# Regrouping the token-major transposes and the conv-cache transposes at the head of the delta step on the tensor engine

A Trainium2 kernel in raw Bass, reviewed for correctness before it was run.

## The reference

~~~python
import jax, jax.numpy as jnp
from jax import lax
import numpy as np
D_MODEL = 2048
BATCH = 1
SEQ = 256
DEPTH = 2
DEC_BATCH = 8
DEC_SEQ = 8
PAST_LEN = 2048
PAGE_SIZE = 128
N_MIXERS = 2
N_DELTA_LAYERS = (DEPTH + 1) // N_MIXERS
N_POOL_LAYERS = DEPTH // N_MIXERS
EXPAND = 2
D_INNER = EXPAND * D_MODEL
HEAD_DIM = 128
N_QK_HEADS = D_MODEL // HEAD_DIM
N_V_HEADS = D_INNER // HEAD_DIM
QK_DIM = N_QK_HEADS * HEAD_DIM
CONV_WIDTH = 4
CONV_DIM = 2 * QK_DIM + D_INNER
DELTA_IN_DIM = CONV_DIM + D_INNER + 2 * N_V_HEADS
CHUNK = 64
POOL_WINDOWS = (2, 4, 8, 16)
N_POOL_GROUPS = len(POOL_WINDOWS)
POOL_GROUP_DIM = D_INNER // N_POOL_GROUPS
POOL_BUF = max(POOL_WINDOWS) - 1
NORM_EPS = 1e-6
kernel_name = 'hybrid_gated_delta_pool_decoder_step'
def rmsnorm(x, w):
    xf = x.astype(jnp.float32)
    y = xf * lax.rsqrt(jnp.mean(xf * xf, axis=-1, keepdims=True) + NORM_EPS)
    return (y * w.astype(jnp.float32)).astype(x.dtype)
def l2norm(x):
    return x * lax.rsqrt(jnp.sum(x * x, axis=-1, keepdims=True) + NORM_EPS)
def causal_conv(x, buf, w):
    t = x.shape[1]
    xp = jnp.concatenate([buf.astype(x.dtype), x], axis=1)
    y = w[0] * xp[:, 0:t]
    for j in range(1, CONV_WIDTH):
        y = y + w[j] * xp[:, j:j + t]
    return jax.nn.silu(y), xp[:, -(CONV_WIDTH - 1):].astype(buf.dtype)
def _to_chunks(a, n, c):
    b, t = a.shape[:2]
    a = jnp.pad(a, [(0, 0), (0, n * c - t)] + [(0, 0)] * (a.ndim - 2))
    a = a.reshape((b, n, c) + a.shape[2:])
    return jnp.transpose(a, (1, 0, 3, 2) + tuple(range(4, a.ndim)))
def gated_delta_rule(q, k, v, g, beta, s0):
    b, t, h, _ = q.shape
    dv = v.shape[-1]
    c = min(CHUNK, t)
    n = -(-t // c)
    q, k, v = _to_chunks(q, n, c), _to_chunks(k, n, c), _to_chunks(v, n, c)
    g, beta = _to_chunks(g, n, c), _to_chunks(beta, n, c)
    gc = jnp.cumsum(g, axis=-1)
    diff = gc[..., :, None] - gc[..., None, :]
    incl = jnp.tril(jnp.ones((c, c), dtype=bool))
    strict = jnp.tril(jnp.ones((c, c), dtype=bool), -1)
    decay_incl = jnp.exp(jnp.where(incl, diff, -jnp.inf))
    decay_strict = jnp.where(strict, decay_incl, 0.0)
    kb = k * beta[..., None]
    lmat = jnp.einsum('nbhcd,nbhed->nbhce', kb, k) * decay_strict
    eye = jnp.eye(c, dtype=jnp.float32)
    tmat = lax.linalg.triangular_solve(lmat + eye, jnp.broadcast_to(eye, lmat.shape),
                                       left_side=True, lower=True, unit_diagonal=True)
    u_base = jnp.einsum('nbhce,nbhef->nbhcf', tmat, v * beta[..., None])
    w_dec = jnp.einsum('nbhce,nbhed->nbhcd', tmat, kb * jnp.exp(gc)[..., None])
    qk = jnp.einsum('nbhcd,nbhed->nbhce', q, k) * decay_incl
    qg = q * jnp.exp(gc)[..., None]
    g_last = gc[..., -1]
    kdec = k * jnp.exp(g_last[..., None] - gc)[..., None]
    def step(s, xs):
        u_b, w_c, qg_c, qk_c, kd_c, gl = xs
        u = u_b - jnp.einsum('bhcd,bhde->bhce', w_c, s)
        o = jnp.einsum('bhcd,bhde->bhce', qg_c, s) + jnp.einsum('bhce,bhef->bhcf', qk_c, u)
        s = s * jnp.exp(gl)[..., None, None] + jnp.einsum('bhcd,bhce->bhde', kd_c, u)
        return s, o
    s_final, o = lax.scan(step, s0, (u_base, w_dec, qg, qk, kdec, g_last))
    o = jnp.transpose(o, (1, 0, 3, 2, 4)).reshape(b, n * c, h, dv)[:, :t]
    return o, s_final
def delta_mixer(h, s0, conv_buf, w_in, conv_w, a_log, dt_bias, o_norm_w, w_out):
    b, t, _ = h.shape
    proj = h @ w_in
    qkv, z, beta_raw, a_raw = jnp.split(
        proj, [CONV_DIM, CONV_DIM + D_INNER, CONV_DIM + D_INNER + N_V_HEADS], axis=-1)
    qkv, conv_new = causal_conv(qkv, conv_buf, conv_w)
    q, k, v = jnp.split(qkv.astype(jnp.float32), [QK_DIM, 2 * QK_DIM], axis=-1)
    rep = N_V_HEADS // N_QK_HEADS
    q = jnp.repeat(l2norm(q.reshape(b, t, N_QK_HEADS, HEAD_DIM)) * (HEAD_DIM ** -0.5), rep, axis=2)
    k = jnp.repeat(l2norm(k.reshape(b, t, N_QK_HEADS, HEAD_DIM)), rep, axis=2)
    v = v.reshape(b, t, N_V_HEADS, HEAD_DIM)
    beta = jax.nn.sigmoid(beta_raw.astype(jnp.float32))
    g = -jnp.exp(a_log.astype(jnp.float32)) * jax.nn.softplus(
        a_raw.astype(jnp.float32) + dt_bias.astype(jnp.float32))
    o, s_new = gated_delta_rule(q, k, v, g, beta, s0.astype(jnp.float32))
    o = rmsnorm(o, o_norm_w) * jax.nn.silu(z.astype(jnp.float32).reshape(b, t, N_V_HEADS, HEAD_DIM))
    out = o.reshape(b, t, D_INNER).astype(h.dtype) @ w_out
    return out, s_new.astype(s0.dtype), conv_new
def pool_mixer(h, buf, start_pos, w_in, w_group, scale, w_out):
    b, t, _ = h.shape
    proj = h @ w_in
    u, z = jnp.split(proj, [D_INNER], axis=-1)
    xp = jnp.concatenate([buf.astype(u.dtype), u], axis=1).astype(jnp.float32)
    cs = jnp.pad(jnp.cumsum(xp, axis=1), ((0, 0), (1, 0), (0, 0)))
    end = cs[:, POOL_BUF + 1:POOL_BUF + 1 + t]
    pos = start_pos + jnp.arange(t, dtype=jnp.int32)
    means = []
    for gi, win in enumerate(POOL_WINDOWS):
        sl = slice(gi * POOL_GROUP_DIM, (gi + 1) * POOL_GROUP_DIM)
        start = cs[:, POOL_BUF + 1 - win:POOL_BUF + 1 - win + t, sl]
        cnt = jnp.minimum(pos + 1, win).astype(jnp.float32)[None, :, None]
        means.append((end[..., sl] - start) / cnt)
    pooled = jnp.concatenate(means, axis=-1) - xp[:, POOL_BUF:]
    mixed = jnp.einsum('btgc,gcd->btgd', pooled.reshape(b, t, N_POOL_GROUPS, POOL_GROUP_DIM),
                       w_group.astype(jnp.float32)).reshape(b, t, D_INNER)
    y = mixed * scale.astype(jnp.float32) * jax.nn.silu(z.astype(jnp.float32))
    out = y.astype(h.dtype) @ w_out
    return out, xp[:, -POOL_BUF:].astype(buf.dtype)
def setup_inputs(seed: int = 0) -> dict:
    key = jax.random.key(seed)
    ks = jax.random.split(key, 20)
    f32 = jnp.float32
    nd, npl = N_DELTA_LAYERS, N_POOL_LAYERS
    dt = jnp.exp(jax.random.uniform(ks[7], (nd, N_V_HEADS), f32, np.log(1e-3), np.log(1e-1)))
    return {
        'x_prompt': jax.random.normal(ks[0], (BATCH, SEQ, D_MODEL), f32),
        'x_sample': jax.random.normal(ks[1], (DEC_BATCH, DEC_SEQ, D_MODEL), f32),
        'state_delta': 0.1 * jax.random.normal(ks[2], (nd, DEC_BATCH, N_V_HEADS, HEAD_DIM, HEAD_DIM), f32),
        'cache_conv': jax.random.normal(ks[3], (nd, DEC_BATCH, CONV_WIDTH - 1, CONV_DIM), f32),
        'cache_pool': jax.random.normal(ks[4], (npl, DEC_BATCH, POOL_BUF, D_INNER), f32),
        'norm_w': 1.0 + 0.02 * jax.random.normal(ks[5], (DEPTH, D_MODEL), f32),
        'final_norm_w': 1.0 + 0.02 * jax.random.normal(ks[6], (D_MODEL,), f32),
        'delta_w_in': jax.random.normal(ks[8], (nd, D_MODEL, DELTA_IN_DIM), f32) * D_MODEL ** -0.5,
        'delta_conv_w': jax.random.normal(ks[9], (nd, CONV_WIDTH, CONV_DIM), f32) * CONV_WIDTH ** -0.5,
        'delta_a_log': jnp.log(jax.random.uniform(ks[10], (nd, N_V_HEADS), f32, 1.0, 16.0)),
        'delta_dt_bias': dt + jnp.log(-jnp.expm1(-dt)),
        'delta_o_norm_w': 1.0 + 0.02 * jax.random.normal(ks[11], (nd, HEAD_DIM), f32),
        'delta_w_out': jax.random.normal(ks[12], (nd, D_INNER, D_MODEL), f32) * D_INNER ** -0.5,
        'pool_w_in': jax.random.normal(ks[13], (npl, D_MODEL, 2 * D_INNER), f32) * D_MODEL ** -0.5,
        'pool_w_group': jax.random.normal(ks[14], (npl, N_POOL_GROUPS, POOL_GROUP_DIM, POOL_GROUP_DIM), f32) * POOL_GROUP_DIM ** -0.5,
        'pool_scale': 1.0 + 0.02 * jax.random.normal(ks[15], (npl, D_INNER), f32),
        'pool_w_out': jax.random.normal(ks[16], (npl, D_INNER, D_MODEL), f32) * D_INNER ** -0.5,
    }
def reference(x_prompt, x_sample, state_delta, cache_conv, cache_pool, norm_w, final_norm_w,
              delta_w_in, delta_conv_w, delta_a_log, delta_dt_bias, delta_o_norm_w, delta_w_out,
              pool_w_in, pool_w_group, pool_scale, pool_w_out):
    bp = x_prompt.shape[0]
    s_zero = jnp.zeros((bp,) + state_delta.shape[2:], state_delta.dtype)
    c_zero = jnp.zeros((bp,) + cache_conv.shape[2:], cache_conv.dtype)
    p_zero = jnp.zeros((bp,) + cache_pool.shape[2:], cache_pool.dtype)
    hp, hs = x_prompt, x_sample
    sd_p, cc_p, cp_p, sd_s, cc_s, cp_s = [], [], [], [], [], []
    for i in range(DEPTH):
        j = i // N_MIXERS
        np_in, ns_in = rmsnorm(hp, norm_w[i]), rmsnorm(hs, norm_w[i])
        if i % N_MIXERS == 0:
            ws = (delta_w_in[j], delta_conv_w[j], delta_a_log[j], delta_dt_bias[j],
                  delta_o_norm_w[j], delta_w_out[j])
            op, sp, cp = delta_mixer(np_in, s_zero, c_zero, *ws)
            os_, ss, cs = delta_mixer(ns_in, state_delta[j], cache_conv[j], *ws)
            sd_p.append(sp); cc_p.append(cp); sd_s.append(ss); cc_s.append(cs)
        else:
            ws = (pool_w_in[j], pool_w_group[j], pool_scale[j], pool_w_out[j])
            op, pp = pool_mixer(np_in, p_zero, 0, *ws)
            os_, ps = pool_mixer(ns_in, cache_pool[j], PAST_LEN, *ws)
            cp_p.append(pp); cp_s.append(ps)
        hp = hp + op
        hs = hs + os_
    y_prompt = rmsnorm(hp, final_norm_w)
    y_sample = rmsnorm(hs, final_norm_w)
    new_state_delta_p = jnp.stack(sd_p)
    new_cache_conv_p = jnp.stack(cc_p)
    new_cache_pool_p = jnp.stack(cp_p)
    new_state_delta_s = jnp.stack(sd_s)
    new_cache_conv_s = jnp.stack(cc_s)
    new_cache_pool_s = jnp.stack(cp_s)
    return (y_prompt, y_sample, new_state_delta_p, new_cache_conv_p, new_cache_pool_p,
            new_state_delta_s, new_cache_conv_s, new_cache_pool_s)
_drawn_inputs = setup_inputs
def setup_inputs(seed=0):
    import zlib
    import numpy as np
    out = dict(_drawn_inputs(seed))
    spreads = {}
    factors = {'final_norm_w': 2.789, 'delta_o_norm_w': 4.822, 'pool_scale': 6.801}
    for name, (base, spread) in spreads.items():
        noise = np.random.default_rng([zlib.crc32(name.encode()), seed]).standard_normal(out[name].shape)
        drawn = base * np.exp(spread * noise) if base else spread * noise
        out[name] = __import__('jax').numpy.asarray(drawn.astype(out[name].dtype))
    for name, factor in factors.items():
        out[name] = (out[name] * factor).astype(out[name].dtype)
    return out
~~~

## The kernel before

This version failed with a data race:

~~~text
PsumBankConflict: PSUM bank conflict (core 0): Activation READ(ps) and the earlier PE WRITE(ps) both use PSUM bank 5, partitions 0-31, and nothing orders them: the earlier instruction is PE instruction #459 and engine Activation is only synchronized with PE instructions through #451. Two engines may not access one 2048-byte PSUM bank within the same 32-partition quadrant at the same time, reads included and whether or not their bytes overlap (here partitions 0-127 on PE and 0-127 on Activation): the bank is one single-ported RAM per partition and the hardware does not arbitrate. On trn2 the NEFF runs to completion and NRT reports TRAINIUM_NC_ERROR_TYPE_PSUM_COLLISION (NRT_EXEC_COMPLETED_WITH_ERR, code 1004), a colliding read can return corrupted data and a colliding Activation or DVE write is mostly dropped; measured for every pairing of a PE write, an Activation read or write and a DVE read or write in one block, clean across quadrants and across banks. Order the two with a semaphore wait, or put them on different banks. (neuron-cc's scheduler fences such pairs, in a pass concourse does not run; Tile serializes the accesses to each PSUM bank.)
Prior Instruction I-5731 :  PE Matmult out=[dt.float32@ps_set+2944:[[4096, 128], [1, 128]]] in=[dt.float32@ident_55_set:[[128, 128], [1, 128]], dt.float32@samp_74_set+256:[[384, 128], [1, 128]]] start_tensor_calc=True stop_tensor_calc=True is_transpose=True tile_size=(128, 128) tile_position=(0, 0) 
[cut]
~~~

Parts that the change does not touch are left out, as marked.

~~~python
import concourse.bass as bass
from concourse import mybir
P = 128
NPT, NSEQ, SLEN = 256, 8, 8
T = NPT + NSEQ * SLEN
DM, DI = 2048, 4096
KT = DM // P
NH = DM // P
QKV = 2 * DM + DI
TAPS = 4
SW = SLEN + TAPS - 1
S_AT = NPT + TAPS - 1
CW = S_AT + NSEQ * SW
CV = CW - (TAPS - 1)
WINDOWS = (2, 4, 8, 16)
NG = len(WINDOWS)
PB = max(WINDOWS) - 1
PSW = SLEN + PB
PS_AT = PB + NPT
PW = PS_AT + NSEQ * PSW
EPS = 1e-6
NEG = -1e30
TILE_LEVELS = 6
S_LEVELS = 3
PK = 4
LEAD = 2
F32, F32R, U8 = mybir.dt.float32, mybir.dt.float32r, mybir.dt.uint8
ALU = mybir.AluOpType
ACT = mybir.ActivationFunctionType
HEADS = 4
OUT_A = HEADS + 12 * NH
POOL = OUT_A + 64
OUT_B = POOL + 40 * NG
EARLY = 6
J_POOL = 16
J_OUT_B = J_POOL + 12 * NG
V_SCALE, V_O = 3 * KT, 5 * KT
GC, NBETA, HBETA, NBE, EGC, DEC = (5 * k for k in range(6))
EGL = 30
def build(nc, x_prompt, x_sample, state_delta, cache_conv, cache_pool, norm_w, final_norm_w, delta_w_in,
# ... lines 41 to 77 left out
    gate = place(a, "gate", [2, T])
    samp = place(a, "samp", [3, P])
    k_tok = place(a, "k_tok", [3, P])
    k_t = place(a, "k_t", [3, P])
# ... lines 82 to 159 left out
    ps = nc.alloc_psum_tensor("ps", [P, 8, 512], F32)
    D0, D1, D2, D3 = (ps[:, n, :] for n in (4, 5, 6, 7))
    ht_dram = nc.dram_tensor("ht_save", (P, KT * T), F32, kind="Internal").ap()
    gc_dram = nc.dram_tensor("gc_rows", (NH * 5, P), F32, kind="Internal").ap()
    sems = {}
    def E(name):
        if name not in sems:
            sems[name] = nc.alloc_semaphore(name)
# ... lines 168 to 172 left out
    ENG = ("pe", "act", "dve", "pool")
# ... lines 174 to 343 left out
    def delta_pool(pool):
# ... lines 345 to 355 left out
        NB = P // SLEN
# ... lines 357 to 449 left out
    def delta_act(act):
# ... lines 451 to 542 left out
        def silus(i):
# ... lines 544 to 549 left out
            for q in range(2):
                sc.activation(samp[:, q, :].rearrange("p (o b s) -> p o b s", o=2, b=NSEQ),
                              sample_cols(q, q + 1).to_broadcast([P, 2, NSEQ, SLEN]), ACT.Copy)
            sc.activation(samp[:, 2, :].rearrange("p (o b s) -> p o b s", o=2, b=NSEQ), sample_cols(2, 4), ACT.Copy
                          ).then_inc(E("samp"), 1)
        def branch_hi(ch):
            sc.activation(xhi[:, 4 * ch:4 * ch + 4, :], branch[:, 4 * ch:4 * ch + 4, :], ACT.Copy).then_inc(E("b_hi"), 1)
        def delta(n, split, cached, store, next_silus, begun):
# ... lines 558 to 562 left out
            for q, bank, before in ((1, D1, 2), (0, D0, 1)):
                act.wait_ge(E("qkv_ps"), n * 3 - before)
                for u in range(3):
                    last = sc.activation(sq_tok[:, q, P * u:P * u + P], bank[:, P * u:P * u + P], ACT.Square,
# ... lines 567 to 577 left out
            for half in range(2):
                last = sc.activation(kq_blocks(1, half), samp[:, 0, 32 * half:32 * half + 32].rearrange("p (b s) -> p b s", s=SLEN),
                                     ACT.Copy)
            last.then_inc(E("kq_m"), 1)
# ... lines 582 to 650 left out
    def delta_dve(dve):
# ... lines 652 to 787 left out
        def delta(n, d, split, conv_next, weights_next, decays_next, silus_next, begun):
# ... lines 789 to 799 left out
            v.tensor_scalar(small[:, 3:6], small[:, 57:60], 4 * EPS, None, ALU.add).then_inc(E("sums"), 1)
            dve.wait_ge(E("qkv_ps"), n * 3)
            v.tensor_tensor(vb[:, 0:4, :], blocks(D2, 4), wide(cur[:, HBETA:HBETA + 4], 4), ALU.mult)
            v.tensor_scalar(vb[:, 4, :], D1[:, 384:512], cur[:, HBETA + 4:HBETA + 5], None, ALU.mult).then_inc(E("vb"), 1)
# ... lines 804 to 843 left out
                    decays_next()
                if k == 3:
                    dve.wait_ge(E("ksqs_ps"), n)
                    dve.wait_ge(E("rqe"), n)
                    v.scalar_tensor_tensor(vb[:, 4, :], D3[:, 256:384], cur[:, NBE + 4:NBE + 5], vb[:, 4, :], ALU.mult, ALU.add
                                           ).then_inc(E("r4"), 1)
                    v.tensor_scalar(o_m[:, 4, :], D3[:, 384:512], small[:, 20:21], None, ALU.mult).then_inc(E("o4"), 1)
            dve.wait_ge(E("y5"), n)
            for h in range(2):
                r = slice(64 * h, 64 * h + 64)
                v.tensor_copy(ym[r, :, 64 * h:64 * h + 64], yc[r, :, :])
            dve.wait_ge(E("lp6"), n)
            v.tensor_copy(p6[0:64, :, :], blocks(D0[0:64, 0:256], 4)).then_inc(E("p6"), 1)
            split(9)
            conv_next(1, 1)
            dve.wait_ge(E("u_sb"), n * 2 - 1)
            v.tensor_tensor(ud[:], u_m[:, 0:2, :], wide(cur[:, DEC:DEC + 4:2], 2), ALU.mult).then_inc(E("ud"), 1)
            dve.wait_ge(E("d_mask"), 2 * n)
            v.tensor_tensor(udm[:], u_m[:, 2:3, :].to_broadcast([P, 4, P]), wide(dmask[:], 4), ALU.mult).then_inc(E("udm"), 1)
            dve.wait_ge(E("au_ps"), n * 2 - 1)
            dve.wait_ge(E("o4"), n)
            v.tensor_scalar(o_m[:, 0:4:2, :], blocks(D2[:, 0:256], 2), small[:, 8:9], None, ALU.mult)
            v.scalar_tensor_tensor(o_m[:, 4, :], D2[:, 256:384], small[:, 10:11], o_m[:, 4, :], ALU.mult, ALU.add
                                   ).then_inc(E("o_c0"), 1)
            dve.wait_ge(E("ksqs1"), n)
            for q in range(2):
                u = 2 * q + 1
                last = v.scalar_tensor_tensor(vb[:, u, :], D1[:, P * q:P * q + P], cur[:, NBE + u:NBE + u + 1], vb[:, u, :],
                                              ALU.mult, ALU.add)
            last.then_inc(E("r1"), 1)
            for q in range(2):
                last = v.tensor_scalar(o_m[:, 2 * q + 1, :], D1[:, 256 + P * q:384 + P * q], small[:, 17 + 2 * q:18 + 2 * q],
                                       None, ALU.mult)
            last.then_inc(E("o1"), 1)
            conv_next(1, 2)
            dve.wait_ge(E("u_sb"), n * 2)
            dve.wait_ge(E("sp_ps"), n * 2 - 1)
            v.tensor_tensor(ud[:], u_m[:, 0:2, :], wide(cur[:, DEC + 1:DEC + 5:2], 2), ALU.mult).then_inc(E("ud"), 1)
            dve.wait_ge(E("au_ps"), n * 2)
            dve.wait_ge(E("o1"), n)
            v.scalar_tensor_tensor(o_m[:, 1:4:2, :], blocks(D0[:, 0:256], 2), small[:, 9:10], o_m[:, 1:4:2, :], ALU.mult, ALU.add
                                   ).then_inc(E("o_all"), 1)
            dve.wait_ge(E("sp_ps"), n * 2)
            for q in range(2):
                last = v.scalar_tensor_tensor(s_p[:, q, :], s_p[:, q, :], cur[:, EGL + 2 + q:EGL + 3 + q],
                                              D1[:, P * q:P * q + P], ALU.mult, ALU.add)
            last.then_inc(E("sp_final"), 1)
            def states(q):
                dve.wait_ge(E("ss_ps"), n)
                h = q % 2
                w = s_s[:, 4 * h:4 * h + 4, q // 2, :]
                v.tensor_tensor(w, blocks((D0, D1, D2, D3)[q], 4), w, ALU.add).then_inc(E("ss_sum"), 1)
            conv_next(1, 3)
            dve.wait_ge(E("osq"), n * 5)
            v.tensor_scalar(small[:, 24:29], small[:, 48:53], 1.0 / P, EPS, ALU.mult, ALU.add).then_inc(E("osum_sb"), 1)
            split(10)
            dve.wait_ge(E("s_scaled"), n)
            states(0)
            states(1)
            dve.wait_ge(E("ro"), n)
            v.tensor_tensor(o_m[:], o_m[:], wide(small[:, 32:37], 5), ALU.mult).then_inc(E("on"), 1)
            states(2)
            states(3)
            silus_next()
            split(11)
            dve.wait_ge(E("ot_ps"), n)
            b = branch[:, bass.ds(d * 2, 2), :]
            v.scalar_tensor_tensor(b[:, :, 0:NPT], blocks(D0, 2), vecs[:, V_O:V_O + 1], gate[:, :, 0:NPT], ALU.mult, ALU.mult)
            v.scalar_tensor_tensor(b[:, :, NPT:T], blocks(D1[:, 0:P], 2), vecs[:, V_O:V_O + 1], gate[:, :, NPT:T],
                                   ALU.mult, ALU.mult).then_inc(E("dve_round"), 1)
        for j in range(8, 12 + LEAD):
            split_lo(dve, HEADS + j, j % 4)
        dve.wait_ge(E("table"), 1)
        conv_weights(0)
        for half in range(2):
            for j in range(TAPS):
                conv(0, half, j)
        silus(0)
        decay_exponents(0)
        v.tensor_copy(small[:, 62:63], ones[:, 0:1]).then_inc(E("dve_round"), 1)
        with dve.Fori(1, NH) as i:
            delta(i, i - 1, lambda j, i=i: split_lo(dve, i * 12 + (HEADS + LEAD + j), (LEAD + j) % 4),
                  lambda half, j, i=i: conv(i, half, j), lambda i=i: conv_weights(i), lambda i=i: decay_exponents(i),
                  lambda i=i: silus(i), lambda: None)
        def early_job(j):
            dve.wait_ge(E("w_used"), OUT_A + 4 * j + 4)
            dve.wait_ge(E("ht_in"), 16)
            tiles = ht[:, 2 * j:2 * j + 2, :]
            v.tensor_tensor(tiles, ps[:, 2 * (j % 2):2 * (j % 2) + 2, 0:T], tiles, ALU.add).then_inc(E(f"free{j % 2}"), 1)
        def out_split(j):
            split_lo(dve, OUT_A + LEAD + j, (LEAD + j) % 4)
            if j in (3, 7):
                early_job(j // 4)
        def out_begun():
            for ch in range(1, 4):
                branch_lo(ch)
        dve.wait_ge(E("z_evac"), NH)
        for pair in range(2):
            v.tensor_copy(small[:, 14 + pair:15 + pair], ones[:, 0:1]).then_inc(E(f"free{pair}"), 1)
        branch_lo(0)
        delta(NH, NH - 1, out_split, lambda half, j: None, lambda: None, lambda: None, lambda: None, out_begun)
        early_job(2)
    def delta_pe(pe):
        mm = nc.tensor.matmul
        tr = nc.tensor.transpose
        def one(out, lhsT, rhs):
            return mm(out, lhsT, rhs, start=True, stop=True)
        pe.wait_ge(E("ident"), 1)
        pe.wait_ge(E("x_in"), 48)
        for k in range(KT):
            if k >= 4:
                pe.wait_ge(E("odd_tiles" if k % 2 else "even_tiles"), (k - 4) // 2 + 1)
            b = ps[:, 4 + k % 4, :]
            tr(b[:, 0:P], xtok[:, 0, P * k:P * k + P], ident[:])
            tr(b[:, P:2 * P], xtok[:, 1, P * k:P * k + P], ident[:])
            tr(b[:, 2 * P:T], xtok[0:64, 2, P * k:P * k + P], ident[0:64, 0:64]).then_inc(E("tiles_t"), 1)
            if k == 3:
                pe.wait_ge(E("rows_in"), 128)
                tr(ps[:, 1, 0:V_O + 1], vrow[0:V_O + 1, :], ident[0:V_O + 1, 0:V_O + 1]).then_inc(E("vecs_ps"), 1)
                for h in range(2):
                    last = tr(ps[:, 2, P * h:P * h + P], crow[:, h, :], ident[:])
                last.then_inc(E("vecs_ps"), 1)
            if k >= 3:
                q = k - 3
                pe.wait_ge(E("sq_odd" if q % 2 else "sq_even"), q // 2 + 1)
                pe.wait_ge(E("consts"), 8)
                mm(ps[:, 0, 0:T], ones[:], sq[:, q % 4, :], start=q == 0, stop=False).then_inc(E("sq_used"), 1)
        for q in range(KT - 3, KT):
            pe.wait_ge(E("sq_odd" if q % 2 else "sq_even"), q // 2 + 1)
            mm(ps[:, 0, 0:T], ones[:], sq[:, q % 4, :], start=False, stop=q == KT - 1).then_inc(E("sq_used"), 1)
        for k in range(KT):
            if k % 4 == 0:
                pe.wait_ge(E("w_lo"), k // 4 + 1)
            pe.wait_ge(E("x_lo"), k + 1)
            w, o = slice(P * (k % 4), P * (k % 4) + P), ps[:, 3, 0:T]
            mm(o, whi[:, k // 4, w], xhi[:, k, :], start=k == 0, stop=False)
            mm(o, whi[:, k // 4, w], xlo[:, k, :], start=False, stop=False)
            last = mm(o, wlo[:, k // 4, w], xhi[:, k, :], start=False, stop=k == KT - 1)
            if k % 4 == 3:
                last.then_inc(E("w_used"), 1)
        pe.wait_ge(E("g_in"), 1)
        for q, c0 in enumerate((0, P, T - P)):
            last = tr(D0[:, P * q:P * q + P], gfeat[:, c0:c0 + P], ident[:])
        last.then_inc(E("g_pe"), 1)
        pe.wait_ge(E("w_used"), 4)
        pe.wait_ge(E("vecs"), 2)
        pe.wait_ge(E("ms"), 1)
        def project(i, at, count):
            for p in range(at, at + count):
                job, k = p // KT, p % KT
                n = i * 12 + (HEADS + p // PK)
                if k == 0 and not isinstance(i, int):
                    pe.wait_ge(E(("z_evac", "v_evac", "qk_evac")[job]), i if job < 2 else i + 1)
                if k == 0 and isinstance(i, int) and job == 2:
                    pe.wait_ge(E("qk_evac"), 1)
                if k % PK == 0:
                    pe.wait_ge(E("w_lo"), n + 1)
                last = k_tile((p // PK) % 4, k % PK, xhi, xlo, k, job % 2, k == 0, k == KT - 1)
                if k % PK == PK - 1:
                    last.then_inc(E("w_used"), 1)
        def cache_in(i):
            for q in range(4):
                last = tr(D0[:, 384 + 24 * q:408 + 24 * q], cc_in[0:24, q, :], ident[0:24, 0:24])
            last.then_inc(E("cc_t"), 1)
        def cache_out(i):
            pe.wait_ge(E("tail"), i + 1)
            pe.wait_ge(E("ident"), 1)
            for q in range(4):
                last = tr(D3[0:27, P * q:P * q + P], tail[:, q, :], ident[:])
            last.then_inc(E("cc_o"), 1)
        pe.wait_ge(E("g_in"), 2)
        pe.wait_ge(E("consts"), 16)
        one(D1[:, 0:64], shift[:], gtail[:]).then_inc(E("g_pe"), 1)
        project(0, 0, 16)
        pe.wait_ge(E("g_vec"), 3)
        for q in range(3):
            one(D2[:, 32 * q:32 * q + 32], (tri_p if q < 2 else tri_s)[:], gg[:, q, :])
        for q in range(3):
            one(D2[:, 96 + 32 * q:128 + 32 * q], (ones if q < 2 else blk_s)[:], gg[:, q, :])
        one(D3[:, 0:256], ones[0:64, :], gsb[0:64, :, :].rearrange("p b h -> p (b h)")).then_inc(E("g_pe"), 1)
        project(0, 16, 8)
        pe.wait_ge(E("g_vec"), 8)
        tr(D1[0:80, 0:P], gct[:], ident[:]).then_inc(E("g_pe"), 1)
        pe.wait_ge(E("g_vec"), 7)
        pe.wait_ge(E("cc_landed"), 48)
        cache_in(0)
        project(0, 24, 12)
        pe.wait_ge(E("cc_evac"), 1)
        cache_out(0)
        project(0, 36, 12)
        pe.wait_ge(E("g_vec"), 9)
        pe.wait_ge(E("cc_out"), 1)
        one(D2[:, 0:1], ident[:], ones[:, 0:1]).then_inc(E("pe_round"), 1)
        def delta(n, fill, cached_landed, cached_in, cached_out, cached_gone):
            fill(4)
            rounds(pe, n)
            cached_landed()
            pe.wait_ge(E("samp"), n)
            tr(D1[:, 0:P], silu[:, 1, 0:P], ident[:])
            tr(D1[:, P:2 * P], silu[:, 1, P:2 * P], ident[:])
            tr(D1[:, 2 * P:3 * P], samp[:, 1, :], ident[:]).then_inc(E("qkv_ps"), 1)
            tr(D0[:, 0:P], silu[:, 0, 0:P], ident[:])
            tr(D0[:, P:2 * P], silu[:, 0, P:2 * P], ident[:])
            tr(D0[:, 2 * P:3 * P], samp[:, 0, :], ident[:]).then_inc(E("qkv_ps"), 1)
            cached_in()
            tr(D1[:, 3 * P:4 * P], samp[:, 2, :], ident[:])
            for u in range(4):
                last = tr(D2[:, P * u:P * u + P], silu[:, 2 + u // 2, P * (u % 2):P * (u % 2) + P], ident[:])
            last.then_inc(E("qkv_ps"), 1)
            fill(8)
            pe.wait_ge(E("k_tok"), n)
            for u in range(3):
                last = tr(D3[:, P * u:P * u + P], k_tok[:, u, :], ident[:])
            last.then_inc(E("kn_ps"), 1)
            fill(2)
            pe.wait_ge(E("k_t"), n)
            pe.wait_ge(E("squares"), n * 2)
            for u in range(3):
                last = one(D0[:, P * u:P * u + P], k_t[:, u, :], k_t[:, u, :])
            last.then_inc(E("kk_ps"), 1)
            pe.wait_ge(E("vb"), n)
            for u in range(3):
                q = silu[:, 0, P * u:P * u + P] if u < 2 else samp[:, 0, :]
                last = one(D2[:, P * u:P * u + P], k_t[:, u, :], q)
            last.then_inc(E("qk_ps"), 1)
            fill(4)
            def turned(dst0, dst1, src, name, samples):
                for u in range(5 if samples else 4):
                    o = dst0[:, P * u:P * u + P] if u < 4 else dst1[:, 0:P]
                    last = tr(o, src[:, u, :], ident[:])
                last.then_inc(E(name), 1)
            G = (slice(0, 64), slice(64, P))
            pe.wait_ge(E("ident"), 1)
            pe.wait_ge(E("x0"), n)
            for u in range(5):
                for h, r in enumerate(G):
                    last = one(D1[r, 64 * u:64 * u + 64], x0[r, u, :], ident[r, 64 * h:64 * h + 64])
            last.then_inc(E("xt"), 1)
            fill(1)
            for k in range(1, TILE_LEVELS):
                units = 5 if k < S_LEVELS else 4
                pe.wait_ge(E("ident"), 1)
                pe.wait_ge(E(f"y{k - 1}"), n)
                for u in range(units):
                    for h, r in enumerate(G):
                        last = one(D0[r, 32 * u:32 * u + 32].rearrange("p (j b) -> p j b", b=1 << k),
                                   lmat[r, u, 64 * h:64 * h + 64], half_block(yc[r, u, :], k, 1))
                last.then_inc(E(f"lp{k}"), 1)
                fill((3, 3, 3, 4, 2)[k - 1])
                if k == 2:
                    pe.wait_ge(E("kq_m"), n)
                    pe.wait_ge(E("state_landed"), n * 32)
                    for m in range(2):
                        for b in range(4):
                            for j in range(4):
                                h, q = j % 2, j // 2
                                at = (2 * m + h) * P + 32 * b
                                last = mm(D3[32 * j:32 * j + 32, 256 + P * m:384 + P * m], kq_m[:, at:at + 32],
                                          s_s[:, 4 * h + b, q, :], start=b == 0, stop=b == 3)
                    last.then_inc(E("ksqs_ps"), 1)
                x = x0 if k == 1 else xc
                pe.wait_ge(E("ident"), 1)
                pe.wait_ge(E(f"p{k}"), n)
                for u in range(units):
                    for r in G:
                        if k == 1:
                            last = one(D1[r, 64 * u:64 * u + 64], x[r, u, :], pc[r, 0, u, :])
                        else:
                            last = one(D1[r, 32 * u:32 * u + 32].rearrange("p (j b) -> p j b", b=1 << k),
                                       x[r, u, :], half_block(pc[r, k - 1, u, :], k, 1))
                last.then_inc(E("lxt"), 1)
                for u in range(units):
                    for r in G:
                        if k == 1:
                            last = one(D2[r, 64 * u:64 * u + 64], pc[r, 0, u, :], x[r, u, :])
                        else:
                            last = one(D2[r, 32 * u:32 * u + 32].rearrange("p (j b) -> p j b", b=1 << k),
                                       pc[r, k - 1, u, :], half_block(x[r, u, :], k, 0))
                last.then_inc(E("lx"), 1)
            pe.wait_ge(E("ident"), 1)
            pe.wait_ge(E("y5"), n)
            for u in range(4):
                last = one(D0[0:64, 64 * u:64 * u + 64], lmat[64:P, u, 0:64], yc[64:P, u, :])
            last.then_inc(E("lp6"), 1)
            fill(1)
            pe.wait_ge(E("ident"), 1)
            pe.wait_ge(E("p6"), n)
            for u in range(4):
                last = one(D1[0:64, 64 * u:64 * u + 64], xc[0:64, u, :], p6[0:64, u, :])
            last.then_inc(E("xt6"), 1)
            fill(1)
            pe.wait_ge(E("y6"), n)
            pe.wait_ge(E("r4"), n)
            for q, u in enumerate((0, 2, 4)):
                last = one(D1[:, P * q:P * q + P], ym[:, u, :], vb[:, u, :])
            last.then_inc(E("u_ps"), 1)
            fill(1)
            pe.wait_ge(E("u_sb"), n * 2 - 1)
            for q, u in enumerate((0, 2, 4)):
                last = one(D2[:, P * q:P * q + P], a_t[:, u, :], u_m[:, q, :])
            last.then_inc(E("au_ps"), 1)
            pe.wait_ge(E("ud"), n * 2 - 1)
            one(D0[:, 0:256], k_tok[:, 0, :], ud[:].rearrange("p v c -> p (v c)")).then_inc(E("sp_ps"), 1)
            fill(1)
            pe.wait_ge(E("s0"), n)
            sp2 = s_p[:].rearrange("p v c -> p (v c)")
            one(D1[:, 0:256], k_t[:, 1, :], sp2)
            one(D1[:, 256:512], silu[:, 0, P:2 * P], sp2).then_inc(E("ksqs1"), 1)
            cached_out()
            fill(1)
            pe.wait_ge(E("r1"), n)
            pe.wait_ge(E("o_c0"), n)
            for q, u in enumerate((1, 3)):
                last = one(D2[:, P * q:P * q + P], ym[:, u, :], vb[:, u, :])
            last.then_inc(E("u_ps"), 1)
            fill(1)
            pe.wait_ge(E("u_sb"), n * 2)
            for q, u in enumerate((1, 3)):
                last = one(D0[:, P * q:P * q + P], a_t[:, u, :], u_m[:, q, :])
            last.then_inc(E("au_ps"), 1)
            pe.wait_ge(E("ud"), n * 2)
            pe.wait_ge(E("o1"), n)
            one(D1[:, 0:256], k_tok[:, 1, :], ud[:].rearrange("p v c -> p (v c)")).then_inc(E("sp_ps"), 1)
            fill(3)
            cached_gone()
            pe.wait_ge(E("udm"), n)
            pe.wait_ge(E("o_all"), n)
            pe.wait_ge(E("sp_final"), n)
            for j, bank in enumerate((D0, D1, D2, D3)):
                r = slice(32 * j, 32 * j + 32)
                last = one(bank, k_tok[r, 2, :], udm[r, :, :].rearrange("p b c -> p (b c)"))
            last.then_inc(E("ss_ps"), 1)
            fill(5)
            pe.wait_ge(E("on"), n)
            pe.wait_ge(E("ss_sum"), n * 4 - 2)
            turned(D0, D1, o_m, "ot_ps", True)
            one(D1[:, 256:257], ident[:], ones[:, 0:1]).then_inc(E("pe_round"), 1)
            fill(None)
        def beside(i):
            at = [0]
            def fill(count):
                count = 48 - at[0] if count is None else count
                project(i, at[0], count)
                at[0] += count
            return fill
        with pe.Fori(1, NH) as i:
            fill = beside(i)
            def cached_landed(i=i):
                pe.wait_ge(E("cc_landed"), i * 48 + 48)
            def cached_in(i=i):
                cache_in(i)
            def cached_out(i=i):
                pe.wait_ge(E("cc_evac"), i + 1)
                cache_out(i)
            def cached_gone(i=i):
                pe.wait_ge(E("cc_out"), i + 1)
            delta(i, fill, cached_landed, cached_in, cached_out, cached_gone)
        def beside_last():
            at = [0]
            def fill(count):
                count = 48 - at[0] if count is None else count
                for p in range(at[0], at[0] + count):
                    job, k = p // KT, p % KT
                    if k == 0:
                        pe.wait_ge(E(f"free{job % 2}"), job // 2 + 1)
                    if k % PK == 0:
                        pe.wait_ge(E("w_lo"), OUT_A + p // PK + 1)
                        pe.wait_ge(E("b_lo"), k // PK + 1)
                    last = k_tile((p // PK) % 4, k % PK, xhi, xlo, k, job % 2, k == 0, k == KT - 1)
                    if k % PK == PK - 1:
                        last.then_inc(E("w_used"), 1)
                at[0] += count
            return fill
        delta(NH, beside_last(), lambda: None, lambda: None, lambda: None, lambda: None)
    def norm_root(act, r):
        act.wait_ge(E("ms"), r + 1)
        nc.scalar.activation(rb2[:], rb2[:], ACT.Sqrt).then_inc(E("rms"), 1)
    def norm_scale(dve, r):
        dve.wait_ge(E("ssum"), r)
        nc.vector.tensor_scalar(rb2[:], D0[:, 0:T], 1.0 / DM, EPS, ALU.mult, ALU.add).then_inc(E("ms"), 1)
        dve.wait_ge(E("rms"), r + 1)
        nc.vector.reciprocal(rb2[:], rb2[:]).then_inc(E("rinv"), 1)
        dve.wait_ge(E("rinv"), r + 1)
    def out_sp(sp, r, first, w3):
        for half in range(2):
            with sp.Fori((4, 0)[half] if r == 1 else 1 - half, 8) as j:
                for pc in range(4):
                    load(sp, j * 4 + (first + 32 * half + pc), pc, one_block(pc, w3, KT * half + PK * pc, j * 256))
        if r == 1:
            for pc in range(4):
                load(sp, first + 64 + pc, pc, one_block(pc, pw_in, PK * pc, 0))
        else:
            for ch in range(4):
                c = slice(512 * ch, 512 * ch + 512)
                sp.wait_ge(E("y_tiles"), 4 * ch + 4)
                for g_ in range(2):
                    sp.dma_start(y_prompt[0, P * g_:P * g_ + P, c], ytok[:, g_, c]).then_inc(E("rows_out"), 16)
                sp.dma_start(y_sample.rearrange("b s c -> (b s) c")[:, c], ytok[0:64, 2, c]).then_inc(E("rows_out"), 16)
            sp.wait_ge(E("rows_out"), 12 * 16)
            sp.wait_ge(E("cc_dma"), 96 * NH)
            sp.wait_ge(E("delta_out"), 48 * NH + 16)
            sp.wait_ge(E("cp_dma"), 32 * NH + 16)
    def out_pool(pool, r):
        for j in range(1, 7):
            pool.wait_ge(E("sqp"), 8 * (r - 1) + j + 1)
            if j > 1:
# ... lines 1250 to 1621 left out
_INS = ("x_prompt", "x_sample", "state_delta", "cache_conv", "cache_pool", "norm_w", "final_norm_w", "delta_w_in",
        "delta_conv_w", "delta_a_log", "delta_dt_bias", "delta_o_norm_w", "delta_w_out", "pool_w_in", "pool_w_group",
        "pool_scale", "pool_w_out")
_OUTS = ((1, NPT, DM), (NSEQ, SLEN, DM), (1, 1, 2 * NH, P, P), (1, 1, TAPS - 1, QKV), (1, 1, PB, DI),
         (1, NSEQ, 2 * NH, P, P), (1, NSEQ, TAPS - 1, QKV), (1, NSEQ, PB, DI))
def kernel(**inputs):
# ... lines 1628 to 1633 left out
    for name in _INS:
        a = _np.ascontiguousarray(inputs[name])
        arrays[f"in_{name}_dram"] = a
        args.append(nc.dram_tensor(f"in_{name}_dram", a.shape, _mybir.dt.from_np(a.dtype), kind="ExternalInput").ap())
    for i, shape in enumerate(_OUTS):
        args.append(nc.dram_tensor(f"out_{i}_dram", shape, _mybir.dt.float32, kind="ExternalOutput").ap())
# ... lines 1640 to 1643 left out
~~~

## The change

At the start of each delta step the tensor engine turns the key, query and value tiles into token-major form in PSUM banks D1, D0 and D2, and signals each bank with one `qkv_ps` increment. The change gathers every write to a bank ahead of that bank's increment. The sample-value transpose into `D1[:, 3P:4P]` joins the key group, and the conv-cache transposes into `D0[:, 384:480]` go before the last query transpose. A reader that has waited for its bank's increment then finds the tensor engine finished with that bank, while the semaphore counts stay the same.

~~~diff
--- before.py
+++ after.py
@@ -1040,14 +1040,14 @@
             cached_landed()
             pe.wait_ge(E("samp"), n)
             tr(D1[:, 0:P], silu[:, 1, 0:P], ident[:])
             tr(D1[:, P:2 * P], silu[:, 1, P:2 * P], ident[:])
-            tr(D1[:, 2 * P:3 * P], samp[:, 1, :], ident[:]).then_inc(E("qkv_ps"), 1)
+            tr(D1[:, 2 * P:3 * P], samp[:, 1, :], ident[:])
+            tr(D1[:, 3 * P:4 * P], samp[:, 2, :], ident[:]).then_inc(E("qkv_ps"), 1)
             tr(D0[:, 0:P], silu[:, 0, 0:P], ident[:])
             tr(D0[:, P:2 * P], silu[:, 0, P:2 * P], ident[:])
+            cached_in()
             tr(D0[:, 2 * P:3 * P], samp[:, 0, :], ident[:]).then_inc(E("qkv_ps"), 1)
-            cached_in()
-            tr(D1[:, 3 * P:4 * P], samp[:, 2, :], ident[:])
             for u in range(4):
                 last = tr(D2[:, P * u:P * u + P], silu[:, 2 + u // 2, P * (u % 2):P * (u % 2) + P], ident[:])
             last.then_inc(E("qkv_ps"), 1)
             fill(8)
~~~

## The check

The check is the build for the chip, then a run in the instruction-level simulator with its race detector on. The run must end, and the outputs must be finite and agree with the reference within bounds. The ways it can end:

A. it passes
B. a data race: two accesses to the same memory (SBUF, PSUM or DRAM) that nothing orders, a PSUM bank conflict among them
C. a semaphore race: a wait that different increments can meet, or an increment or clear that is not ordered with a wait and can change what the wait sees
D. deadlock or hang: instructions wait on each other for ever, whether the build finds the cycle, the simulator stops, or the run times out
E. NaN or inf turns up in an output or on the way
F. wrong values: finite, but they differ from the reference by more than the check allows
G. a read of memory that was never written or still holds another tile's data, or an access out of bounds
H. the build refuses the kernel: no space, an operand or instruction that the hardware rules do not allow, or a check of the builder such as low-precision accumulation
I. the chip stops the program with an error

## The review, before the run

**The reported conflict (D1, bank 5).** ACT waits `qkv_ps >= n*3 - 2` and squares `D1[:, 0:384]`. Previously PE wrote `D1[:, 384:512]` eight instructions after that increment. All four D1 transposes now precede it, and the increment sits on the last one. This pair is closed.

**D0 (bank 4).** The old order had the same fault here: `cached_in()` wrote `D0[:, 384:480]` after the D0 increment that ACT's query squares wait for. It now precedes the increment.

The cost is that `cc_t` fires before the last D0 transpose. A reader that waited only for `cc_t` would now conflict with that transpose. The `cached` callback belongs to ACT's `delta`, and DVE's `delta` takes no such argument. If ACT runs it after the squares, it has already passed `qkv_ps >= 3n - 1`. That body is not shown, so some doubt stays.

**Counts.** `qkv_ps` still rises three per trip, against waits of 3n-2, 3n-1 and 3n. `cc_t` still rises once per `cache_in`. The moved instructions contain no wait, so no new cycle can form. In the last delta `cached_in` is empty and the D0 increment still fires.

**Operands.** `samp[:, 2, :]` is written by the ACT instruction that carries `samp`, and PE waits `samp >= n` first. `cc_in` is covered by `cached_landed()`, which still comes earlier. Columns 0:384 and 384:480 of D0 are disjoint. These transposes do not accumulate, so the order within a bank does not alter values.

**DVE's read of `D1[:, 384:512]`.** It follows `qkv_ps >= 3n` and the `sums` instruction. The latter consumes ACT's accumulated squares, so ACT's squares of D1 are over by then.

**Middle of the step.**
- `kk_ps` into D0 waits `squares >= 2n` and `k_t`.
- `qk_ps` into D2 waits `vb`.
- `cache_out` into D3 follows `ud`, which DVE issues after its `o4` read of D3.
- The second `u_ps` into D2 waits `o_c0`, and the second `sp_ps` into D1 waits `o1`.
- `ss_ps` over all four banks waits `o_all` and `sp_final`, with `cached_gone` for D3.
- `turned` into D0 and D1 waits `ss_sum >= 4n - 2`, so states 0 and 1 have been read.

**End of the step: least trust.** The last write of `turned(D0, D1, o_m, "ot_ps", True)` goes to `D1[:, 0:P]` and raises `ot_ps`. The very next PE instruction is `one(D1[:, 256:257], ident[:], ones[:, 0:1]).then_inc(E("pe_round"), 1)`. It writes column 256 of bank 5 on all 128 partitions, with no wait before it.

DVE does `dve.wait_ge(E("ot_ps"), n)`, reads D0, then reads `blocks(D1[:, 0:P], 2)` for the sample half of `branch`. Its knowledge of PE ends at the transpose that raised `ot_ps`, one instruction short of the `one`. `pe_round` cannot help: the prologue raises it to 1, and step n raises it to n+1 only with this same `one`. DVE next meets that value through `rounds`, in the following step.

So a PE write and a DVE read of bank 5, partitions 0-127, are unordered. This is the same pattern as the reported fault: a write into a bank after the increment that released it. Disjoint columns are no defence. The Trainium skill's page "PSUM — Partial Sum Buffer" says that two engines on one bank and quadrant collide even at different addresses, and asks for ordering by bank.

The detector judges by ordering, so it should report this in whichever order the pair executes. The earlier run stopped near the head of the delta step, before this place. The pair recurs on every trip, so the first should be enough. Moving the `one` ahead of the `ot_ps` increment, or into a bank with no reader then, would close it.

**Build and numerics.** Shapes and dtypes are unchanged, and nothing new is read uninitialised.

Chances: A 8%, B 86%, C 1%, D 1%, E 1%, F 2%, G 0.5%, H 0.5%, I 0%.

Forecast: B

## The result

The version failed with a data race.

~~~text
PsumBankConflict: PSUM bank conflict (core 0): DVE READ(ps) and the earlier PE WRITE(ps) both use PSUM bank 5, partitions 0-31, and nothing orders them: the earlier instruction is PE instruction #946 and engine DVE is only synchronized with PE instructions through #945. Two engines may not access one 2048-byte PSUM bank within the same 32-partition quadrant at the same time, reads included and whether or not their bytes overlap (here partitions 0-127 on PE and 0-127 on DVE): the bank is one single-ported RAM per partition and the hardware does not arbitrate. On trn2 the NEFF runs to completion and NRT reports TRAINIUM_NC_ERROR_TYPE_PSUM_COLLISION (NRT_EXEC_COMPLETED_WITH_ERR, code 1004), a colliding read can return corrupted data and a colliding Activation or DVE write is mostly dropped; measured for every pairing of a PE write, an Activation read or write and a DVE read or write in one block, clean across quadrants and across banks. Order the two with a semaphore wait, or put them on different banks. (neuron-cc's scheduler fences such pairs, in a pass concourse does not run; Tile serializes the accesses to each PSUM bank.)
Prior Instruction I-6316 :  PE Matmult out=[dt.float32@ps_set+2816:[[4096, 128], [1, 1]]] in=[dt.float32@ones_56_set:[[128, 128], [1, 1]], dt.float32@ident_55_set:[[128, 128], [1, 128]]] start_tensor_calc=True stop_tensor_calc=True tile_size=(128, 128) tile_position=(0, 0)  update:S[pe_round]++1
Current Instruction I-4056 : DVE TensorScalarPtr out=[dt.float32@branch_54_set:R[DVE_tmp_4054][[10240, 128], [320, 2], [1, 64]]] in=[dt.float32@ps_set+2560:[[4096, 128], [1, 128]], dt.float32@vecs_62_set+80:[[96, 128], [1, 1]], dt.float32@gate_73_set+256:[[640, 128], [320, 2], [1, 64]]] op0=AluOpType.mult reverse0=False op1=AluOpType.mult reverse1=False apply_transpose=False is_tensor_scalar_addr=False is_scalar_tensor_tensor=True is_tensor_tensor_scan=False negate_second_output=False  update:S[dve_round]++1
~~~

## The repair

A later version passed the same check. Against the failing version:

~~~diff
--- before.py
+++ after.py
@@ -900,19 +900,19 @@
             dve.wait_ge(E("s_scaled"), n)
             states(0)
             states(1)
             dve.wait_ge(E("ro"), n)
             v.tensor_tensor(o_m[:], o_m[:], wide(small[:, 32:37], 5), ALU.mult).then_inc(E("on"), 1)
             states(2)
             states(3)
             silus_next()
             split(11)
-            dve.wait_ge(E("ot_ps"), n)
+            dve.wait_ge(E("pe_round"), n + 1)
             b = branch[:, bass.ds(d * 2, 2), :]
             v.scalar_tensor_tensor(b[:, :, 0:NPT], blocks(D0, 2), vecs[:, V_O:V_O + 1], gate[:, :, 0:NPT], ALU.mult, ALU.mult)
             v.scalar_tensor_tensor(b[:, :, NPT:T], blocks(D1[:, 0:P], 2), vecs[:, V_O:V_O + 1], gate[:, :, NPT:T],
                                    ALU.mult, ALU.mult).then_inc(E("dve_round"), 1)
         for j in range(8, 12 + LEAD):
             split_lo(dve, HEADS + j, j % 4)
         dve.wait_ge(E("table"), 1)
         conv_weights(0)
         for half in range(2):
@@ -1170,20 +1170,19 @@
             pe.wait_ge(E("o_all"), n)
             pe.wait_ge(E("sp_final"), n)
             for j, bank in enumerate((D0, D1, D2, D3)):
                 r = slice(32 * j, 32 * j + 32)
                 last = one(bank, k_tok[r, 2, :], udm[r, :, :].rearrange("p b c -> p (b c)"))
             last.then_inc(E("ss_ps"), 1)
             fill(5)
             pe.wait_ge(E("on"), n)
             pe.wait_ge(E("ss_sum"), n * 4 - 2)
-            turned(D0, D1, o_m, "ot_ps", True)
-            one(D1[:, 256:257], ident[:], ones[:, 0:1]).then_inc(E("pe_round"), 1)
+            turned(D0, D1, o_m, "pe_round", True)
             fill(None)
         def beside(i):
             at = [0]
             def fill(count):
                 count = 48 - at[0] if count is None else count
                 project(i, at[0], count)
                 at[0] += count
             return fill
         with pe.Fori(1, NH) as i:
~~~

## Which parts matter

Each of these was run through the same check:

- only the part of the repair at lines 909 to 909 (from `dve.wait_ge(E("ot_ps"), n)`) of the failing version: passed the check
- only the part of the repair at lines 1179 to 1180 (from `turned(D0, D1, o_m, "ot_ps", True)`) of the failing version: deadlocked ("DeadlockException: Deadlock detected! / simulate(): machine quiescent with 5 timeline(s) still parked — deadlock: /   core 0 I-10558: parked on SemWait { wait: SyncWait { sync_type: semaphore, id: 107, ant_name: Some("w_lo"), wait_mode: sem_ge_reg, wait_value: None, wait_reg: Some("SP_tmp_429") }, receive_overhead_ns: 0 }")

## Why

**The fault.** At the end of each delta step PE runs two adjacent lines:

- `turned(D0, D1, o_m, "ot_ps", True)`
- `one(D1[:, 256:257], ident[:], ones[:, 0:1]).then_inc(E("pe_round"), 1)`

The fifth transpose of `turned` writes `D1[:, 0:P]` and raises `ot_ps`. The `one` then writes column 256 of the same bank and raises `pe_round`. No wait stands between them.

DVE does `dve.wait_ge(E("ot_ps"), n)`, reads D0, then reads `blocks(D1[:, 0:P], 2)`. Its wait covers PE up to the transpose and not the `one`. Nothing else orders the D1 read against that write.

**Matching the message.** D1 is `ps[:, 5, :]`, which starts at element 5 * 512 = 2560. The PE write at `ps_set+2816` is 2560 + 256, the `one`, and it carries `update:S[pe_round]++1`. The DVE read at `ps_set+2560` is the sample half of `branch`, with `update:S[dve_round]++1`.

The instruction numbers fit too. The body of `k_tile` is not printed; suppose it issues six matmuls.

- PE's prologue is then 48 + 3 + 16 + 48 + 3 + 1 + 288 + 7 + 1 + 4 + 4 + 1 = 424 instructions.
- `fill(4)` makes 448, so the first three D1 transposes are #449 to #451. The earlier run reported exactly "through #451" and a conflicting write at #459, eight later.
- From #459 to the `one` there are 44 tiles of six matmuls, 264, and 223 other instructions. 459 + 487 = 946.

So #945 is the last transpose of `turned` and #946 is the `one`, in the first delta body. If the tool numbers instructions statically, this fixes the place but not the trip.

The regrouping under review does not cause this. It removed the report at #459, and the run then reached a conflict that both versions contain.

**The repair.** Line 909, `dve.wait_ge(E("pe_round"), n + 1)`, passes on its own. The prologue raises `pe_round` to 1 and step n's `one` raises it to n + 1. The wait therefore covers the `one` and, as PE's matmuls and transposes complete in program order, the transposes before it. This is a cure: PE's write to the bank is finished before DVE reads it.

Lines 1179 to 1180 alone deadlock. In PE's order `turned(D0, D1, o_m, "pe_round", True)` now raises `pe_round`, and no printed line raises `ot_ps` any more. In DVE's order the wait `dve.wait_ge(E("ot_ps"), n)` still comes after `split(11)` and before `dve_round`. With n = 1 it needs a count of 1 and the count stays 0. DVE waits for an increment that no longer exists, and the others stop behind it. The printed part of the message shows only one of the five parked timelines, a wait on `w_lo`; that `w_lo` depends on DVE's later `split_lo` calls is an inference.

Within the full repair, lines 1179 to 1180 drop the dummy matmul and the duplicate semaphore. They are not needed for the pass, and are safe only together with line 909.

**Not settled.** Whether the accesses overlapped in simulated time is not shown. Moving the `one` ahead of the `ot_ps` increment was not run.

## On a chip

It could do harm on a chip: the Trainium skill's page "PSUM — Partial Sum Buffer" says that a TensorE write and a VectorE read in one bank and quadrant at once raise `PSUM_COLLISION` (status 1004), even at disjoint columns, and that colliding reads mostly return wrong data. Here that could corrupt the sample half of `branch`. DVE reads D0 first and the `one` follows its transpose at once, so the two may seldom or never meet in time; nothing shown measures that.

## The review in hindsight

The review named the conflict exactly: the `one` into `D1[:, 256:257]`, DVE's read of `blocks(D1[:, 0:P], 2)`, bank 5, with DVE's knowledge ending "one instruction short of the `one`". The deciding step was to carry the pattern of the old report past the edited lines. At the end of the step it found PE writing a bank again after the increment that had released that bank to a reader. It also noted that the earlier run had stopped before this place, so that run could not vouch for it.

One small gap concerns the fix. The review says "`pe_round` cannot help", which is true of the waits as they stood. The same paragraph had already worked out that step n raises `pe_round` to n+1, and waiting for that value at DVE's read is the one-line repair that passed. The review offered only moving the `one` or giving it another bank, and neither was run.

## What to carry to other kernels

When a PSUM conflict has been repaired by moving writes ahead of an increment, look through the rest of the step for the same pattern: a write to a bank after the increment that lets another engine read it. Tiny marker matmuls count as writes, and different columns do not separate them from a reader in the same bank and quadrant. A reader should wait on the increment of the last write to its bank before the read. When an increment is moved to another semaphore, move the waits on the old one too: here changing only the wait passed, because `pe_round` was already raised, while changing only PE's side left the old wait unmet and deadlocked.
